# A change to a kernel

A Trainium2 kernel in Tile. Each change is traced through the code before it is run; then its result is given, and at the end why.

## The inputs

From the reference program:

~~~python
D_MODEL = 2048
BATCH = 1
SEQ = 256
DEPTH = 1
CHUNK = 64
GLA_HEADS = 4
GLA_DK = 128
GLA_DV = 256
GLA_QK = GLA_HEADS * GLA_DK
GLA_V = GLA_HEADS * GLA_DV
GLA_LORA = 16
GLA_TAU = 16.0
RWKV_HEADS = 16
RWKV_HD = 64
RWKV_W = RWKV_HEADS * RWKV_HD
DECAY_LORA = 96
AAA_LORA = 96
GATE_LORA = 256
GN_EPS = 64e-5
N_BRANCH = 2
D_FF = 5632
NORM_EPS = 1e-6
GLA_SPLITS = (GLA_QK, GLA_QK, GLA_V, GLA_V, GLA_LORA)
GLA_IN = 2 * GLA_QK + 2 * GLA_V + GLA_LORA
RWKV_SPLITS = (RWKV_W, RWKV_W, RWKV_W, DECAY_LORA, AAA_LORA, GATE_LORA)
RWKV_IN = 3 * RWKV_W + DECAY_LORA + AAA_LORA + GATE_LORA
D_IN = GLA_IN + RWKV_IN + N_BRANCH * D_MODEL
BRANCH_IN = GLA_V + RWKV_W
kernel_name = "hybrid_gla_rwkv7_macaron_block"
_first_inputs = setup_inputs
_narrow_inputs = setup_inputs
~~~

The reference program's inputs, by name, type and shape:

~~~text
x: float32 [1, 256, 2048]
ffn1_norm: float32 [1, 2048]
ffn1_wg: float32 [1, 2048, 5632]
ffn1_wu: float32 [1, 2048, 5632]
ffn1_wd: float32 [1, 5632, 2048]
mix_norm: float32 [1, 2048]
w_in: float32 [1, 2048, 10704]
gla_w_a2: float32 [1, 16, 512]
gla_b_a: float32 [1, 512]
gla_gn_w: float32 [1, 256]
rwkv_mu: float32 [1, 3520]
rwkv_w0: float32 [1, 1024]
rwkv_w_w2: float32 [1, 96, 1024]
rwkv_a0: float32 [1, 1024]
rwkv_w_a2: float32 [1, 96, 1024]
rwkv_w_g2: float32 [1, 256, 1024]
rwkv_k_k: float32 [1, 1024]
rwkv_k_a: float32 [1, 1024]
rwkv_r_k: float32 [1, 16, 64]
rwkv_lnx_w: float32 [1, 1024]
rwkv_lnx_b: float32 [1, 1024]
gate_b: float32 [1, 4096]
w_branch: float32 [1, 2048, 2048]
w_out: float32 [1, 2048, 2048]
ffn2_norm: float32 [1, 2048]
ffn2_wg: float32 [1, 2048, 5632]
ffn2_wu: float32 [1, 2048, 5632]
ffn2_wd: float32 [1, 5632, 2048]
final_norm: float32 [2048]
~~~

## The kernel

This version passes the check below.

~~~python
import math
from contextlib import ExitStack, contextmanager
import numpy as np
import concourse.bacc as bacc
import concourse.bass as bass
import concourse.tile as tile
from concourse import mybir
from concourse._compat import with_exitstack
from concourse.bass_utils import run_bass_kernel_spmd
F32 = mybir.dt.float32
F32R = mybir.dt.float32r
U8 = mybir.dt.uint8
AF = mybir.ActivationFunctionType
ALU = mybir.AluOpType
AX = mybir.AxisListType
P = 128
SEQ = 256
D = 2048
D_FF = 5632
CH = 64
NB = 512
NT = SEQ // P
EPS = 1e-6
GN_EPS = 64e-5
DECAY = math.exp(-0.5)
Q_OFF, K_OFF, V_OFF, R_OFF, A_OFF = 0, 512, 1024, 2048, 3072
RR_OFF, RK_OFF, RV_OFF, LORA_OFF, GATE_OFF = 3088, 4112, 5136, 6160, 6608
C_ID, C_ME, C_MO, C_MI, C_EYE, C_BLK, C_SCAN, C_SEL = 0, 128, 192, 256, 320, 384, 512, 1024
C_MSK = 1026
C_N = C_MSK + 12 * 64
LEVELS = (1, 2, 4, 8, 16, 32)
R_F1, R_MIX, R_F2, R_W0, R_A0, R_KK, R_KA, R_RK = 0, 16, 32, 48, 56, 64, 72, 80
R_MUR, R_MUK, R_BA, R_MUW, R_MUA, R_MUG = 88, 96, 104, 108, 109, 110
R_N = 112
def constants():
    c = np.zeros((P, C_N), np.float32)
    i = np.arange(P)
    s = i % CH
    t = np.arange(CH)
    c[:, C_ID:C_ID + P] = np.eye(P)
    strict = (s[:, None] < t[None, :]).astype(np.float32)
    low = (i < CH)[:, None]
    c[:, C_ME:C_ME + CH] = np.where(low, -strict, strict)
    c[:, C_MO:C_MO + CH] = np.where(low, strict, -strict)
    c[:, C_MI:C_MI + CH] = s[:, None] <= t[None, :]
    c[:, C_EYE:C_EYE + CH] = s[:, None] == t[None, :]
    c[:, C_BLK:C_BLK + P] = (i[:, None] // CH) == (i[None, :] // CH)
    c[:, C_SCAN:C_SCAN + 512] = (np.arange(512) % CH != 0)[None, :]
    c[:, C_SEL:C_SEL + 2] = (i[:, None] // CH) == np.arange(2)[None, :]
    for n, w in enumerate(LEVELS):
        same = (s[:, None] // (2 * w)) == (t[None, :] // (2 * w))
        row = same & ((s[:, None] // w) % 2 == 1) & ((t[None, :] // w) % 2 == 0)
        col = same & ((s[:, None] // w) % 2 == 0) & ((t[None, :] // w) % 2 == 1)
        c[:, C_MSK + 2 * n * CH:C_MSK + (2 * n + 1) * CH] = row
        c[:, C_MSK + (2 * n + 1) * CH:C_MSK + (2 * n + 2) * CH] = col
    return c
@with_exitstack
def block_kernel(ctx, tc, A, out, dbg=None):
    nc = tc.nc
    PSUM, DRAM = bass.MemoryType.PSUM, bass.MemoryType.DRAM
    const = ctx.enter_context(tc.tile_pool(name="const", bufs=1))
    actp = ctx.enter_context(tc.tile_pool(name="actp", bufs=1))
    small = ctx.enter_context(tc.tile_pool(name="small", bufs=4))
    tiny = ctx.enter_context(tc.tile_pool(name="tiny", bufs=4))
    dram = ctx.enter_context(tc.tile_pool(name="dram", bufs=1, space=DRAM))
    pmm = ctx.enter_context(tc.tile_pool(name="pmm", bufs=4, space=PSUM))
    psm = ctx.enter_context(tc.tile_pool(name="psm", bufs=4, space=PSUM))
    cnt = [0]
    def nm(s):
        cnt[0] += 1
        return f"{s}_{cnt[0]}"
    def mk(pool, shape, tag, dtype=F32, bufs=None):
        return pool.tile(shape, dtype, tag=tag, name=nm(tag), bufs=bufs)
    def h2(shape):
        return mk(small, shape, "h2")
    def tn(shape, tag, bufs=2):
        return mk(tiny, shape, tag, bufs=bufs)
    def pst(shape):
        return mk(psm, shape, "ps")
    def tap(name, ap):
        if dbg and name in dbg:
            nc.sync.dma_start(dbg[name], ap)
    @contextmanager
    def phase(name):
        with tc.tile_pool(name=name, bufs=1, reuse_waits="tile") as pool:
            yield pool
    def mm(*args, **kw):
        tc.keep_in_program_order(nc.tensor.matmul(*args, **kw))
    def tr(*args):
        tc.keep_in_program_order(nc.tensor.transpose(*args))
    now, side = [0.0], []
    def later(gen, delay=0.0):
        side.append([now[0] + delay, len(side), gen])
    def step(task):
        wait = next(task[2], None)
        if wait is None:
            side.remove(task)
        else:
            task[0] = max(task[0], now[0] - 3.0) + wait
    def tick(us):
        now[0] += us
        for task in sorted(side, key=lambda a: a[0]):
            if task[0] <= now[0]:
                step(task)
    def drain(until=None):
        while side and not (until and until()):
            step(min(side, key=lambda a: a[0]))
    cst = const.tile([P, C_MSK], F32, name="cst")
    msk = const.tile([P, 2 * len(LEVELS), CH], U8, name="msk")
    vec = const.tile([P, R_N], F32, name="vec")
    nc.sync.dma_start(cst[:, 0:P], A["c_f32"][:, 0:P])
    ident = cst[:, C_ID:C_ID + P]
    eye = cst[:, C_EYE:C_EYE + CH]
    blk = cst[:, C_BLK:C_BLK + P]
    scanm = cst[:, C_SCAN:C_SCAN + 512]
    mu = A["rwkv_mu"][0]
    vec1 = const.tile([P, 16], F32, name="vec1")
    def first_vector(row1):
        nc.scalar.dma_start(row1, A["ffn1_norm"][0].rearrange("(r c) -> r c", c=P))
        pv = pst([P, 16])
        tr(pv, row1, ident[0:16, 0:16])
        nc.vector.tensor_copy(vec1, pv)
    def vectors(rows):
        nc.gpsimd.memset(rows, 0.0)
        for r0, src in (
            (R_MIX, A["mix_norm"][0]),
            (R_F2, A["ffn2_norm"][0]),
            (R_W0, A["rwkv_w0"][0]),
            (R_A0, A["rwkv_a0"][0]),
            (R_KK, A["rwkv_k_k"][0]),
            (R_KA, A["rwkv_k_a"][0]),
            (R_RK, A["rwkv_r_k"][0].rearrange("h d -> (h d)")),
            (R_MUR, mu[0:1024]),
            (R_MUK, mu[1024:2048]),
            (R_BA, A["gla_b_a"][0]),
            (R_MUG, mu[3264:3520]),
        ):
            v = src.rearrange("(r c) -> r c", c=P)
            nc.gpsimd.dma_start(rows[r0:r0 + v.shape[0], :], v)
        nc.gpsimd.dma_start(rows[R_MUW:R_MUW + 2, 0:96], mu[3072:3264].rearrange("(r c) -> r c", c=96))
        yield 60.0
        pv = pst([P, P])
        tr(pv[:, 0:R_N], rows[0:R_N, :], ident[0:R_N, 0:R_N])
        nc.vector.tensor_copy(vec, pv[:, 0:R_N])
    def col(r, n=P):
        if r < R_MIX:
            return vec1[0:n, r:r + 1]
        return vec[0:n, r:r + 1]
    wts = ctx.enter_context(tc.tile_pool(name="wts", bufs=3))
    loads = []
    def wtiles():
        return mk(wts, [P, 2, NB], "hi", F32R), mk(wts, [P, 2, NB], "lo", F32R)
    def wload(parts, width, tiles=wtiles):
        raw = mk(wts, [P, 4, NB], "raw")
        pieces = 2 if loads else 1
        for src, off, n in parts:
            for k in range(0, 4, 4 // pieces):
                k1 = k + 4 // pieces
                nc.sync.dma_start(raw[:, k:k1, off:off + n], src[k * P:k1 * P].rearrange("(k p) n -> p k n", p=P))
        if loads:
            loads.pop(0)()
        res = []
        for h in range(2):
            hi, lo = tiles()
            src = raw[:, 2 * h:2 * h + 2, 0:width]
            with tc.high_priority():
                nc.scalar.copy(hi[:, :, 0:width], src)
                nc.vector.tensor_sub(lo[:, :, 0:width], src, hi.bitcast(F32)[:, :, 0:width])
            for k in range(2):
                res.append((hi[:, k, 0:width], lo[:, k, 0:width]))
        return res
    def linear(xhl, nk, wsrc, width=NB, ps=None, kgs=None):
        ps = ps or [mk(pmm, [P, NB], "pm") for _ in range(NT)]
        for kg in kgs or range(nk // 4):
            for j, (hi, lo) in enumerate(wload(wsrc(kg * 4 * P), width)):
                kt = 4 * kg + j
                for t in range(NT):
                    xh, xl = xhl(kt, t)
                    o = ps[t][:, 0:width]
                    mm(o, xh, hi, start=kt == 0, stop=False)
                    mm(o, xh, lo, start=False, stop=False)
                    mm(o, xl, hi, start=False, stop=kt == nk - 1)
                tick(6 * width / 2400)
        return ps
    def linear_by_rows(xhl, nk, wsrc, spare, evacuate):
        ws = []
        tiles = (wtiles() if i < 3 else spare() for i in range(nk // 2))
        for t in range(NT):
            ps = mk(pmm, [P, NB], "pm")
            for kt in range(nk):
                if kt == len(ws):
                    ws += wload(wsrc(kt * P), NB, lambda: next(tiles))
                hi, lo = ws[kt]
                xh, xl = xhl(kt, t)
                mm(ps, xh, hi, start=kt == 0, stop=False)
                mm(ps, xh, lo, start=False, stop=False)
                mm(ps, xl, hi, start=False, stop=kt == nk - 1)
            evacuate(t, ps)
    def cols(w, c0, n=NB):
        return lambda r0: [(w[r0:r0 + 4 * P, c0:c0 + n], 0, n)]
    def rsqrt(dst, ss, scale, eps):
        v = tn(list(ss.shape), "rsv")
        h = tn(list(ss.shape), "rsh")
        nc.vector.tensor_scalar(v, ss, scale, eps, ALU.mult, ALU.add)
        nc.gpsimd.memset(h, -0.5)
        nc.gpsimd.tensor_tensor(dst, v, h, ALU.pow)
    def split(hi, lo, src):
        nc.scalar.copy(hi, src)
        nc.vector.tensor_sub(lo, src, hi.bitcast(F32))
    class Normed:
        def __init__(self, x, g0):
            self.x, self.g0, self.done = x, g0, 0
            self.part = tn([P, NT, 4], "part")
            self.rinv = tn([P, NT], "rinv")
            if g0 is not None:
                self.xh = mk(actp, [P, D // P, SEQ], "xh", F32R)
                self.xl = mk(actp, [P, D // P, SEQ], "xl", F32R)
        def stats(self, c, t0=0, t1=NT):
            for t in range(t0, t1):
                sq = h2([P, NB])
                nc.scalar.activation(sq, self.x[:, t, c * NB:(c + 1) * NB], AF.Square,
                                     accum_out=self.part[:, t, c:c + 1])
            if c == 3:
                ss = tn([P, t1 - t0], "ss")
                nc.vector.tensor_reduce(ss, self.part[:, t0:t1], AX.X, ALU.add)
                rsqrt(self.rinv[:, t0:t1], ss, 1.0 / D, EPS)
        def block(self, c):
            x, xh, xl = self.x, self.xh, self.xl
            for kt in range(4 * c, 4 * c + 4, 2):
                yield 1.0
                ps = pst([P, 2, SEQ])
                for j in range(2):
                    for t in range(NT):
                        tr(ps[:, j, t * P:(t + 1) * P], x[:, t, (kt + j) * P:(kt + j + 1) * P], ident)
                for j in range(2):
                    g = col(self.g0 + kt + j)
                    nc.scalar.activation(xh[:, kt + j, :], ps[:, j, :], AF.Copy, scale=g)
                    nc.vector.scalar_tensor_tensor(
                        xl[:, kt + j, :], ps[:, j, :], g, xh.bitcast(F32)[:, kt + j, :], ALU.mult, ALU.subtract)
            self.stats(c)
            self.done += 1
        def __call__(self, kt, t):
            drain(lambda: self.done > kt // 4)
            return self.xh[:, kt, t * P:(t + 1) * P], self.xl[:, kt, t * P:(t + 1) * P]
    def transposed(srcs, hi, lo):
        for t in range(NT):
            yield 2.0
            ps = pst([P, 4, P])
            for j in range(4):
                tr(ps[:, j, :], srcs[t][:, j * P:(j + 1) * P], ident)
            split(hi[:, :, t * P:(t + 1) * P], lo[:, :, t * P:(t + 1) * P], ps)
    def of(tiles):
        def get(kt, t):
            drain(lambda: len(tiles) > kt // 4)
            hi, lo = tiles[kt // 4]
            return hi[:, kt % 4, t * P:(t + 1) * P], lo[:, kt % 4, t * P:(t + 1) * P]
        return get
    def ffn(pool, x, xT, wg, wu, wd, then, by_rows=None):
        for b0, nb in ((0, 4), (4, 4), (8, 3)):
            hid = []
            def hidden(hs):
                hi, lo = mk(pool, [P, 4, SEQ], "hid", F32R, 12), mk(pool, [P, 4, SEQ], "hid", F32R, 12)
                yield from transposed(hs, hi, lo)
                hid.append((hi, lo))
            for b in range(b0, b0 + nb):
                pg = linear(xT, 16, cols(wg, b * NB))
                pu = linear(xT, 16, cols(wu, b * NB))
                hs = []
                for t in range(NT):
                    s = h2([P, NB])
                    nc.scalar.activation(s, pg[t], AF.Silu, scale=xT.rinv[:, t:t + 1])
                    nc.vector.scalar_tensor_tensor(s, pu[t], xT.rinv[:, t:t + 1], s, ALU.mult, ALU.mult)
                    hs.append(s)
                later(hidden(hs))
            xhl = of(hid)
            for c in range(D // NB):
                w = cols(wd[b0 * NB:(b0 + nb) * NB], c * NB)
                if by_rows and b0 == 8 and c == 3:
                    def evacuate(t, ps):
                        xs = x[:, t, 3 * NB:]
                        nc.vector.scalar_tensor_tensor(xs, ps, 0.5, xs, ALU.mult, ALU.add)
                        by_rows(t)
                    def spare():
                        return [mk(pool, [P, 4, SEQ], "hid", F32R, 12).rearrange("p (k a) n -> p k (a n)", k=2) for _ in range(2)]
                    linear_by_rows(xhl, 4 * nb, w, spare, evacuate)
                    break
                pd = linear(xhl, 4 * nb, w)
                for t in range(NT):
                    xs = x[:, t, c * NB:(c + 1) * NB]
                    nc.vector.scalar_tensor_tensor(xs, pd[t], 0.5, xs, ALU.mult, ALU.add)
                if b0 == 8:
                    then(c)
    xd = dram.tile([P, NT, D], F32, name="xd")
    with phase("f1") as f1:
        x = mk(f1, [P, NT, D], "x")
        def xload(c):
            cs = slice(c * NB, (c + 1) * NB)
            for t in range(NT):
                nc.sync.dma_start(x[:, t, cs], A["x"][0, t * P:(t + 1) * P, cs])
        xload(0)
        loads.extend(lambda c=c: xload(c) for c in range(1, 4))
        first_vector(mk(f1, [16, P], "row1"))
        later(vectors(mk(f1, [P, P], "rows")))
        n1 = Normed(x, R_F1)
        for c in range(4):
            later(n1.block(c), 5.0 * c - 3.0)
        n2 = []
        def to_mixer(c):
            if not n2:
                n2.append(Normed(x, R_MIX))
            later(n2[0].block(c), 1.5)
        ffn(f1, x, n1, A["ffn1_wg"][0], A["ffn1_wu"][0], A["ffn1_wd"][0], to_mixer)
        nc.sync.dma_start(cst[:, P:C_MSK], A["c_f32"][:, P:C_MSK])
        mf = mk(f1, [P, 2 * len(LEVELS), CH], "hid", F32, 12)
        nc.gpsimd.dma_start(mf.rearrange("p a b -> p (a b)"), A["c_f32"][:, C_MSK:C_N])
        nc.vector.tensor_copy(msk, mf)
        tap("x1", x)
        nc.gpsimd.dma_start(xd, x)
        xT = n2[0]
        rinv = xT.rinv
        w_in = A["w_in"][0]
        def lora_cols(r0):
            return [(w_in[r0:r0 + 4 * P, A_OFF:A_OFF + 16], 0, 16),
                    (w_in[r0:r0 + 4 * P, LORA_OFF:LORA_OFF + 448], 16, 448)]
        lora_ps = linear(xT, 16, lora_cols, 464)
    mixer = ExitStack()
    mg = mixer.enter_context(phase("mg"))
    def ot():
        return mk(mg, [P, 4, SEQ], "ot", F32R, 6)
    def rowscaled(ps, width=NB):
        res = []
        for t in range(NT):
            s = h2([P, NB])
            nc.scalar.activation(s[:, 0:width], ps[t][:, 0:width], AF.Copy, scale=rinv[:, t:t + 1])
            res.append(s)
        return res
    def chan_major(dsts, srcs, scale=1.0):
        for t in range(NT):
            yield 2.0
            ps = pst([P, 4, P])
            for j in range(4):
                tr(ps[:, j, :], srcs[t][:, j * P:(j + 1) * P], ident)
            j = 0
            for d in dsts:
                n = d.shape[1]
                nc.scalar.mul(d[:, :, t * P:(t + 1) * P], ps[:, j:j + n, :], scale)
                j += n
    def shifted(d, p, m, n=P):
        nc.vector.tensor_sub(d[0:n, 1:SEQ], p[0:n, 0:SEQ - 1], p[0:n, 1:SEQ])
        nc.vector.tensor_scalar(d[0:n, 0:1], p[0:n, 0:1], -1.0, None, ALU.mult)
        nc.vector.scalar_tensor_tensor(p[0:n], d[0:n], m, p[0:n], ALU.mult, ALU.add)
    lora = const.tile([P, 4, SEQ], F32, name="lora")
    gla_a = tn([16, SEQ], "gla_a", 1)
    w_lo, a_lo, g_lo = lora[0:96, 0, :], lora[0:96, 1, :], lora[:, 2:4, :]
    def low_rank(tok):
        for t in range(NT):
            yield 2.0
            ps = pst([P, 4, P])
            psa = pst([P, P])
            tr(ps[0:96, 0, :], tok[t][:, 16:112], ident)
            tr(ps[0:96, 1, :], tok[t][:, 112:208], ident)
            tr(ps[:, 2, :], tok[t][:, 208:336], ident)
            tr(ps[:, 3, :], tok[t][:, 336:464], ident)
            tr(psa[0:16, :], tok[t][:, 0:16], ident)
            ts = slice(t * P, (t + 1) * P)
            nc.scalar.copy(lora[0:96, 0:2, ts], ps[0:96, 0:2, :])
            nc.scalar.copy(lora[:, 2:4, ts], ps[:, 2:4, :])
            nc.scalar.copy(gla_a[:, ts], psa[0:16, :])
        for j, (r, n) in enumerate(((R_MUW, 96), (R_MUA, 96), (R_MUG, P), (R_MUG + 1, P))):
            shifted(h2([P, SEQ]), lora[:, j, :], col(r, n), n)
        nc.scalar.activation(w_lo, w_lo, AF.Tanh)
        nc.scalar.activation(g_lo, g_lo, AF.Sigmoid)
        tap("lora", lora)
    later(low_rank(rowscaled(lora_ps, 464)))
    oglaT = []
    gpx = ExitStack()
    gp = gpx.enter_context(phase("gla"))
    def g1(shape, tag, bufs=1):
        return mk(gp, shape, tag, F32, bufs)
    gk, gq, kdec = g1([P, 4, SEQ], "gk"), g1([P, 4, SEQ], "gq"), g1([P, NT, 4, P], "kdec")
    la, mn = g1([P, 4, SEQ], "la"), g1([P, 4, SEQ], "mn")
    et, gss, gri = g1([P, 16], "et"), g1([P, 8], "gss"), g1([P, 8], "gri")
    wa2, gnw = g1([16, 512], "wa2"), g1([P, 256], "gnw")
    nc.gpsimd.dma_start(wa2, A["gla_w_a2"][0])
    nc.gpsimd.dma_start(gnw, A["gla_gn_w"][0].partition_broadcast(P))
    gv, gr, og = [], [], []
    def gla_keys(tok):
        yield from chan_major([gk], tok)
        for hp in range(2):
            yield 1.0
            ps = pst([P, 2, SEQ])
            for j in range(2):
                h = 2 * hp + j
                mm(ps[:, j, :], wa2[:, h * P:(h + 1) * P], gla_a, start=True, stop=True)
            for j in range(2):
                h = 2 * hp + j
                b = col(R_BA + h)
                nc.scalar.activation(la[:, h, :], ps[:, j, :], AF.Abs, bias=b)
                nc.vector.tensor_scalar(mn[:, h, :], ps[:, j, :], b, 0.0, ALU.add, ALU.min)
        nc.scalar.activation(la, la, AF.Exp, scale=-1.0)
        nc.vector.tensor_scalar(la, la, 1.0, None, ALU.add)
        nc.scalar.activation(la, la, AF.Ln)
        nc.vector.tensor_sub(mn, mn, la)
        for hp in range(2):
            hs = slice(2 * hp, 2 * hp + 2)
            nc.vector.tensor_tensor_scan(la[:, hs, :].rearrange("p h t -> p (h t)"), scanm,
                                         mn[:, hs, :].rearrange("p h t -> p (h t)"), 0.0, ALU.mult, ALU.add)
        cum4 = la.rearrange("p h (c s) -> p (h c) s", s=CH)
        nc.scalar.activation(et, cum4[:, :, CH - 1], AF.Exp, scale=1.0 / 16)
        mn4 = mn.rearrange("p h (c s) -> p (h c) s", s=CH)
        nc.vector.tensor_sub(mn4, cum4[:, :, CH - 1:CH].to_broadcast([P, 16, CH]), cum4)
        nc.scalar.activation(mn, mn, AF.Exp, scale=1.0 / 16)
        nc.vector.tensor_mul(gk, gk, mn)
        yield 18.0
        for t in range(NT):
            ps = pst([P, 4, P])
            for h in range(4):
                tr(ps[:, h, :], gk[:, h, t * P:(t + 1) * P], ident)
            nc.scalar.copy(kdec[:, t], ps)
            yield 1.0
    def gla_out():
        og.extend(g1([P, NT, NB], "og", 2) for _ in range(2))
        state = None
        for c in range(4):
            t, r0 = c // 2, (c % 2) * CH
            new = g1([P, 4, 256], "gst", 2)
            for hp in range(2):
                yield 1.0
                ps = pst([P, 2, 256])
                for j in range(2):
                    h = 2 * hp + j
                    mm(ps[:, j, :], kdec[r0:r0 + CH, t, h, :], gv[hp][r0:r0 + CH, t, j * 256:(j + 1) * 256],
                       start=True, stop=True)
                if state is None:
                    nc.scalar.copy(new[:, 2 * hp:2 * hp + 2, :], ps)
                else:
                    for j in range(2):
                        h = 2 * hp + j
                        nc.vector.scalar_tensor_tensor(new[:, h, :], state[:, h, :], et[:, 4 * h + c:4 * h + c + 1],
                                                       ps[:, j, :], ALU.mult, ALU.add)
            state = new
            yield 1.0
            for hp in range(2):
                yield 1.0
                ps = pst([P, 2, 256])
                for j in range(2):
                    h = 2 * hp + j
                    mm(ps[r0:r0 + CH, j, :], gq[:, h, c * CH:(c + 1) * CH], state[:, h, :], start=True, stop=True)
                nc.vector.tensor_copy(og[hp][r0:r0 + CH, t, :].rearrange("p (j v) -> p j v", j=2), ps[r0:r0 + CH])
        tap("gla_o0", og[0])
        each = [(hp, t, j, 4 * hp + 2 * t + j, slice(j * 256, (j + 1) * 256))
                for hp in range(2) for t in range(NT) for j in range(2)]
        for hp, t, j, i, cs in each:
            nc.scalar.activation(h2([P, 256]), og[hp][:, t, cs], AF.Square, accum_out=gss[:, i:i + 1])
        rsqrt(gri, gss, 1.0 / 256, EPS)
        for hp, t, j, i, cs in each:
            nc.vector.scalar_tensor_tensor(og[hp][:, t, cs], og[hp][:, t, cs], gri[:, i:i + 1], gnw, ALU.mult, ALU.mult)
        yield 4.0
        for hp in range(2):
            while len(gr) <= hp:
                yield 1.0
            nc.vector.tensor_mul(og[hp], og[hp], gr[hp])
            yield 6.0
            hi, lo = ot(), ot()
            yield from transposed([og[hp][:, t, :] for t in range(NT)], hi, lo)
            oglaT.append((hi, lo))
        tap("gla_T0", oglaT[0][0].bitcast(F32))
    later(gla_keys(rowscaled(linear(xT, 16, cols(w_in, K_OFF)))))
    later(chan_major([gq], rowscaled(linear(xT, 16, cols(w_in, Q_OFF))), 128 ** -0.5))
    for res, off, func in ((gv, V_OFF, AF.Copy), (gr, R_OFF, AF.Silu)):
        for i in range(2):
            ps = linear(xT, 16, cols(w_in, off + i * NB))
            v = g1([P, NT, NB], "gvr", 4)
            for t in range(NT):
                nc.scalar.activation(v[:, t, :], ps[t], func, scale=rinv[:, t:t + 1])
            res.append(v)
        if res is gv:
            later(gla_out(), 2.0)
    rk_ps = linear(xT, 16, cols(w_in, RK_OFF))
    drain()
    E, O = slice(0, CH), slice(CH, P)
    ROWS = (E, O)
    orwT = []
    def c4(a):
        return a.rearrange("p (c s) -> p c s", s=CH)
    def bc(a, n=4):
        return a.unsqueeze(1).to_broadcast([a.shape[0], n, a.shape[1]])
    def rt(shape, tag, bufs=2, dtype=F32):
        return mk(rw, shape, tag, dtype, bufs)
    half = []
    def rwkv_in(hh, ps=None):
        rk = [rt([P, 2, SEQ], "rkr", 6) for _ in range(2)]
        later(chan_major(rk, rowscaled(ps or linear(xT, 16, cols(w_in, RK_OFF + hh * NB)))))
        rr = [rt([P, 2, SEQ], "rkr", 6) for _ in range(2)]
        later(chan_major(rr, rowscaled(linear(xT, 16, cols(w_in, RR_OFF + hh * NB)))))
        ps = linear(xT, 16, cols(w_in, RV_OFF + hh * NB))
        rv, vp = rt([P, NT, NB], "rv"), [rt([P, NB], "vp", 2) for _ in range(NT)]
        for t in range(NT):
            nc.scalar.activation(rv[:, t, :], ps[t], AF.Copy, scale=rinv[:, t:t + 1])
        nc.vector.memset(vp[0][0:1, :], 0.0)
        for t in range(NT):
            nc.gpsimd.dma_start(vp[t][1:P, :], rv[0:P - 1, t, :])
        nc.gpsimd.dma_start(vp[1][0:1, :], rv[P - 1:P, 0, :])
        muv = rt([P, NB], "muv", 1)
        nc.gpsimd.dma_start(muv, mu[2048 + hh * NB:2048 + (hh + 1) * NB].partition_broadcast(P))
        for t in range(NT):
            nc.vector.tensor_sub(vp[t], vp[t], rv[:, t, :])
            nc.vector.tensor_mul(vp[t], vp[t], muv)
        for t in range(NT):
            nc.vector.tensor_add(rv[:, t, :], rv[:, t, :], vp[t])
        tap(f"rv{hh}", rv)
        half.append((rk, rr, rv, ot(), ot()))
    def lane(first):
        for p in range(first, 8, 2):
            while len(half) <= p // 4:
                yield 1.0
            rk, rr, rv, hi, lo = half[p // 4]
            pl = p % 4
            yield from pair(p // 4, pl, rk[pl // 2][:, pl % 2, :], rr[pl // 2][:, pl % 2, :], rv, hi, lo)
            finished.append(p)
            if all(i in finished for i in range(4 * (p // 4), 4 * (p // 4) + 4)):
                orwT.append((hi, lo))
    finished = []
    W = 1.9
    def pair(hh, pl, rk, rr, rv, hi, lo):
        p = 4 * hh + pl
        ch = slice(p * P, (p + 1) * P)
        ww, wa, wg2 = rt([96, P], "ww"), rt([96, P], "wa"), rt([P, 2, P], "wg2")
        nc.gpsimd.dma_start(ww, A["rwkv_w_w2"][0][:, ch])
        nc.gpsimd.dma_start(wa, A["rwkv_w_a2"][0][:, ch])
        nc.gpsimd.dma_start(wg2, A["rwkv_w_g2"][0][:, ch].rearrange("(k p) n -> p k n", p=P))
        lns = []
        for name in ("rwkv_lnx_w", "rwkv_lnx_b"):
            ln = rt([P, CH], name)
            v = A[name][0][ch].rearrange("(e d) -> e d", d=CH)
            for e in range(2):
                nc.gpsimd.dma_start(ln[ROWS[1 - e]], v[e, :].partition_broadcast(CH))
            lns.append(ln)
        def et_(tag):
            return rt([P, SEQ], tag, 1)
        shifted(rt([P, SEQ], "sh", 1), rk, col(R_MUK + p))
        shifted(rt([P, SEQ], "sh", 1), rr, col(R_MUR + p))
        kk, rn = et_("kk"), et_("rn")
        nc.vector.tensor_scalar(kk, rk, col(R_KK + p), None, ALU.mult)
        nc.scalar.activation(rn, kk, AF.Square)
        yield 2 * W
        ps = pst([P, 2, SEQ])
        mm(ps[:, 0, :], ww, w_lo, start=True, stop=True)
        mm(ps[:, 1, :], wa, a_lo, start=True, stop=True)
        psn = pst([P, 2, SEQ])
        mm(psn[:, 0, :], blk, rn, start=True, stop=True)
        for k in range(2):
            mm(psn[:, 1, :], wg2[:, k, :], g_lo[:, k, :], start=k == 0, stop=k == 1)
        pt, at, pi = et_("pt"), et_("at"), et_("pi")
        nc.scalar.activation(pt, ps[:, 0, :], AF.Sigmoid, bias=col(R_W0 + p))
        nc.scalar.activation(at, ps[:, 1, :], AF.Sigmoid, bias=col(R_A0 + p))
        nc.vector.tensor_scalar(rn, psn[:, 0, :], 1e-24, None, ALU.max)
        nc.scalar.activation(rn, rn, AF.Sqrt)
        gt = rt([P, SEQ], "gt")
        nc.scalar.copy(gt, psn[:, 1, :])
        nc.vector.tensor_tensor_scan(pi, scanm[:, 0:SEQ], pt, 0.0, ALU.mult, ALU.add)
        nc.vector.reciprocal(rn, rn)
        nc.scalar.activation(pt, pi, AF.Exp, scale=-DECAY)
        nc.scalar.activation(pi, pi, AF.Exp, scale=DECAY)
        pc = rt([P, 4], "pc")
        nc.vector.tensor_copy(pc, c4(pt)[:, :, CH - 1])
        nc.vector.tensor_mul(kk, kk, rn)
        up = rt([P, SEQ], "sh", 1)
        nc.vector.tensor_scalar(up, at, -1.0, col(R_KA + p), ALU.add, ALU.mult)
        nc.vector.scalar_tensor_tensor(rk, up, 1.0, rk, ALU.add, ALU.mult)
        nc.vector.tensor_mul(at, at, kk)
        nc.vector.scalar_tensor_tensor(rn, rr, col(R_RK + p), rk, ALU.mult, ALU.mult)
        tap(f"kk{p}", kk)
        tap(f"km{p}", rk)
        tap(f"pt{p}", pt)
        kr = rt([P, 4, 2, CH], "kr")
        bk = rt([P, 4, 2, CH], "bk")
        for e, r in enumerate(ROWS):
            nc.vector.tensor_mul(kr[r, :, 1 - e, :], c4(rr)[r], c4(pt)[r])
            nc.vector.tensor_mul(kr[r, :, e, 1:CH], c4(kk)[r, :, 1:CH], c4(pt)[r, :, 0:CH - 1])
            nc.vector.tensor_copy(kr[r, :, e, 0:1], c4(kk)[r, :, 0:1])
            nc.vector.tensor_mul(bk[r, :, e, :], c4(at)[r], c4(pi)[r])
            nc.vector.tensor_mul(bk[r, :, 1 - e, :], c4(rk)[r], c4(pi)[r])
        uv = rt([P, 2, 4, CH], "uv")
        for e in range(2):
            for par in range(2):
                src = rv[par * CH:(par + 1) * CH, :, pl * P + e * CH:pl * P + (e + 1) * CH]
                nc.gpsimd.dma_start(uv[ROWS[1 - e], e, :, :].rearrange("s (t r) d -> s t r d", r=2)[:, :, par, :], src)
        yield 14.5
        def quads(ps, lhs, rhs):
            for c in range(4):
                for e, r in enumerate(ROWS):
                    mm(ps[r, c, :], lhs(e, r, c), rhs(e, r, c), start=True, stop=True)
        def own(a):
            return lambda e, r, c: a[r, c, :]
        ak = rt([P, 2, 4, CH], "ak")
        lt = rt([P, 2, 4, P], "lt")
        for e, r in enumerate(ROWS):
            ps = pst([P, 4, P])
            for c in range(4):
                mm(ps[:, c, :], bk[r, c].rearrange("p a s -> p (a s)"),
                                 kr[r, c].rearrange("p a s -> p (a s)"), start=True, stop=True)
            m = (C_ME, C_MO)[e]
            ck, cr = e * CH, (1 - e) * CH
            nc.vector.tensor_mul(ak[:, e], ps[:, :, ck:ck + CH], bc(cst[:, m:m + CH]))
            nc.vector.tensor_mul(lt[:, e, :, cr:cr + CH], ps[:, :, cr:cr + CH], bc(cst[:, C_MI:C_MI + CH]))
        yield W / 2
        for e, r in enumerate(ROWS):
            ps = pst([P, 4, CH])
            for c in range(4):
                tr(ps[:, c, :], bk[r, c].rearrange("p a s -> p (a s)"), ident[r, r])
            nc.scalar.copy(lt[:, e, :, e * CH:(e + 1) * CH], ps)
        psb = pst([P, 4])
        for c in range(4):
            cs = slice(c * CH, (c + 1) * CH)
            for e, r in enumerate(ROWS):
                mm(psb[ROWS[1 - e], c:c + 1], rn[r, cs], cst[r, C_SEL + e:C_SEL + e + 1], start=True, stop=True)
        bon = rt([P, 4], "bon")
        nc.vector.tensor_copy(bon, psb)
        tap(f"bon{p}", bon)
        yield W
        wp = rt([P, 4, CH], "wp")
        ps = pst([P, 4, CH])
        quads(ps, lambda e, r, c: kr[r, c, e, :], lambda e, r, c: ident[r, r])
        nc.scalar.copy(wp, ps)
        ps = pst([P, 4, CH])
        quads(ps, lambda e, r, c: ak[ROWS[1 - e], e, c, :], lambda e, r, c: uv[ROWS[1 - e], e, c, :])
        for e, r in enumerate(ROWS):
            nc.scalar.mul(uv[r, e], ps[r], -1.0)
        xx, xt = rt([P, 4, CH], "xx"), rt([P, 4, CH], "xt")
        def lvl(n, tr, r=slice(0, P)):
            return bc(msk[r, 2 * n + tr, :])
        def nt(e, r, c):
            return ak[r, e, c, :]
        flat = "p c s -> p (c s)"
        nc.vector.tensor_copy(xt, bc(eye))
        for e, r in enumerate(ROWS):
            nc.vector.copy_predicated(xt[r], lvl(0, 1, r), ak[r, e])
        nc.vector.transpose(xx.rearrange(flat), xt.rearrange(flat))
        for n in range(1, len(LEVELS)):
            ps = pst([P, 4, CH])
            quads(ps, nt, own(xx))
            y1 = rt([P, 4, CH], "y1")
            nc.scalar.copy(y1, ps)
            yield W
            ps = pst([P, 4, CH])
            quads(ps, own(xt), own(y1))
            nc.vector.copy_predicated(xx, lvl(n, 0), ps)
            if n < len(LEVELS) - 1:
                nc.vector.transpose(xt.rearrange(flat), xx.rearrange(flat))
            yield W
        ps = pst([P, 4, P])
        quads(ps, own(xx), lambda e, r, c: lt[r, e, c, :])
        for e, r in enumerate(ROWS):
            nc.scalar.copy(lt[r, e], ps[r])
        yield W
        ps = pst([P, 4, P])
        quads(ps, own(wp), lambda e, r, c: lt[r, e, c, :])
        for e, r in enumerate(ROWS):
            nc.vector.tensor_sub(kr[r, :, e, :], bc(eye[r, :]), ps[r, :, e * CH:(e + 1) * CH])
            nc.vector.tensor_sub(kr[r, :, 1 - e, :], kr[r, :, 1 - e, :], ps[r, :, (1 - e) * CH:(2 - e) * CH])
        yl = rt([P, 4, CH], "yl")
        st = None
        for c in range(4):
            yield 2.6
            psf = [pst([P, CH]) for _ in range(2)]
            for e, r in enumerate(ROWS):
                mm(psf[e], lt[:, e, c, :], uv[:, e, c, :], start=True, stop=c == 0)
                if c:
                    mm(psf[e], kr[r, c].rearrange("p a s -> p (a s)"), st[r, :], start=False, stop=True)
            if c < 3:
                new = rt([P, CH], "st")
                for e, r in enumerate(ROWS):
                    nc.vector.tensor_scalar(new[r], psf[e][r], pc[r, c:c + 1], None, ALU.mult)
                st = new
            for e in range(2):
                o = ROWS[1 - e]
                nc.scalar.copy(yl[o, c, :], psf[e][o])
        tap(f"y{p}", yl)
        s1, s2, rs = rt([P, 4], "s1"), rt([P, 4], "s2"), rt([P, 4], "rs")
        sq = rt([P, 4, CH], "sq", 1)
        nc.vector.tensor_reduce(s1, yl, AX.X, ALU.add)
        nc.vector.tensor_scalar(s1, s1, 1.0 / CH, None, ALU.mult)
        nc.vector.tensor_sub(yl, yl, s1.unsqueeze(2).to_broadcast([P, 4, CH]))
        nc.scalar.activation(sq, yl, AF.Square)
        nc.vector.tensor_reduce(s2, sq, AX.X, ALU.add)
        rsqrt(rs, s2, 1.0 / CH, GN_EPS)
        nc.vector.tensor_mul(yl, yl, rs.unsqueeze(2).to_broadcast([P, 4, CH]))
        nc.vector.tensor_mul(yl, yl, bc(lns[0]))
        nc.vector.tensor_add(yl, yl, bc(lns[1]))
        for e in range(2):
            o = ROWS[1 - e]
            nc.vector.tensor_mul(sq[o], uv[o, e], bon[o].unsqueeze(2).to_broadcast([CH, 4, CH]))
        nc.vector.tensor_add(yl, yl, sq)
        yield 9.0
        ps = pst([P, SEQ])
        for c in range(4):
            for e, r in enumerate(ROWS):
                o = ROWS[1 - e]
                mm(ps[r, c * CH:(c + 1) * CH], yl[o, c, :], ident[o, o], start=True, stop=True)
        nc.vector.tensor_mul(gt, gt, ps)
        split(hi[:, pl, :], lo[:, pl, :], gt)
        tap(f"orw{p}", gt)
    gpx.close()
    rwx = ExitStack()
    rw = rwx.enter_context(phase("rw"))
    rwkv_in(0, rk_ps)
    later(lane(0))
    later(lane(1), 30.0)
    rwkv_in(1)
    wb = A["w_branch"][0]
    gb = A["gate_b"][0]
    md = dram.tile([6, P, NT, NB], F32, name="md")
    def gate(c0):
        ps = linear(xT, 16, cols(w_in, GATE_OFF + c0))
        b = mk(mg, [P, NB], "gb", F32, 1)
        nc.sync.dma_start(b, gb[c0:c0 + NB].partition_broadcast(P))
        s = mk(mg, [P, NT, NB], "mg", F32, 2)
        for t in range(NT):
            nc.vector.scalar_tensor_tensor(s[:, t, :], ps[t], rinv[:, t:t + 1], b, ALU.mult, ALU.add)
        nc.scalar.activation(s, s, AF.Sigmoid)
        return s
    xg, xr = of(oglaT), of(orwT)
    for j in range(4):
        s = gate(j * NB)
        ps = linear(xg, 8, cols(wb, j * NB))
        for t in range(NT):
            nc.vector.tensor_mul(s[:, t, :], s[:, t, :], ps[t])
        nc.gpsimd.dma_start(md[j], s)
    for j in range(2, 4):
        nc.gpsimd.dma_start(md[2 + j], gate(D + j * NB))
    sig2 = [gate(D + j * NB) for j in range(2)]
    def removals(j, ps, kg):
        return linear(xr, 8, cols(wb[1024:2048], j * NB), ps=ps, kgs=[kg])
    started = [removals(j, None, 0) for j in range(2)]
    drain()
    rwx.close()
    mt = mixer.enter_context(phase("mt"))
    merged = []
    def merge(j, ps):
        m = mk(mt, [P, NT, NB], "mr", F32, 2)
        nc.gpsimd.dma_start(m, md[j])
        if j < 2:
            s = sig2[j]
        else:
            s = mk(mt, [P, NT, NB], "sg", F32, 2)
            nc.gpsimd.dma_start(s, md[2 + j])
        ps = removals(j, ps or removals(j, None, 0), 1)
        for t in range(NT):
            nc.vector.tensor_mul(s[:, t, :], s[:, t, :], ps[t])
        nc.vector.tensor_add(s, s, m)
        def split_up():
            hi, lo = mk(mt, [P, 4, SEQ], "mt", F32R, 8), mk(mt, [P, 4, SEQ], "mt", F32R, 8)
            yield from transposed([s[:, t, :] for t in range(NT)], hi, lo)
            merged.append((hi, lo))
        later(split_up(), 1.5)
    for j in range(4):
        merge(j, started[j] if j < 2 else None)
    xp = ctx.enter_context(tc.tile_pool(name="xp", bufs=1, side="right", reuse_waits="tile"))
    x = mk(xp, [P, NT, D], "x2")
    nc.gpsimd.dma_start(x, xd)
    xm = of(merged)
    n3 = None
    for c in range(D // NB):
        ps = linear(xm, 16, cols(A["w_out"][0], c * NB))
        for t in range(NT):
            xs = x[:, t, c * NB:(c + 1) * NB]
            nc.vector.tensor_add(xs, xs, ps[t])
        n3 = n3 or Normed(x, R_F2)
        later(n3.block(c), 1.5)
    tap("x2", x)
    mixer.close()
    with phase("f2") as f2:
        n4 = Normed(x, None)
        fn = mk(f2, [P, D], "fn")
        nc.gpsimd.dma_start(fn, A["final_norm"].partition_broadcast(P))
        def final(c):
            n4.stats(c)
            for t in range(NT):
                xs = x[:, t, c * NB:(c + 1) * NB]
                nc.vector.tensor_mul(xs, xs, fn[:, c * NB:(c + 1) * NB])
        def rows_done(t):
            xs = x[:, t, 3 * NB:]
            n4.stats(3, t, t + 1)
            nc.vector.tensor_mul(xs, xs, fn[:, 3 * NB:])
            r = n4.rinv[:, t:t + 1]
            for c0, n in ((0, 640), (1280, 768), (640, 640)):
                cs = slice(c0, c0 + n)
                if c0 == 1280:
                    nc.scalar.activation(x[:, t, cs], x[:, t, cs], AF.Copy, scale=r)
                else:
                    nc.vector.tensor_scalar(x[:, t, cs], x[:, t, cs], r, None, ALU.mult)
                nc.sync.dma_start(out[0, t * P:(t + 1) * P, cs], x[:, t, cs])
        ffn(f2, x, n3, A["ffn2_wg"][0], A["ffn2_wu"][0], A["ffn2_wd"][0], final, rows_done)
def kernel(**inputs):
    nc = bacc.Bacc("TRN2", target_bir_lowering=False, num_devices=1)
    arrays, args = {}, {}
    given = dict(inputs, c_f32=constants())
    for name, a in given.items():
        a = np.ascontiguousarray(a)
        arrays[f"in_{name}_dram"] = a
        args[name] = nc.dram_tensor(f"in_{name}_dram", a.shape, mybir.dt.from_np(a.dtype), kind="ExternalInput").ap()
    out = nc.dram_tensor("out_0_dram", (1, SEQ, D), F32, kind="ExternalOutput").ap()
    with tile.TileContext(nc, schedule_with_timeline_sim=True) as tc:
        block_kernel(tc, args, out)
    r = run_bass_kernel_spmd(nc, [arrays], core_ids=[0])
    return r.results[0]["out_0_dram"]
~~~

## The check

Each version is built for the chip and then run in the instruction-level simulator with its race detector on. The run must end, and the outputs must be finite and agree with the reference within bounds. A version can fail by a data race, a semaphore race, a deadlock, NaN or inf, wrong values, a read of memory that it has not written, or a refusal by the build. The simulator fills memory that was never written with NaN and refuses most reads of bytes that still belong to an earlier tile. Tile gives a tile its slot at its first write; tiles of one tag take their slots in the order in which the code first writes them, while other ready work may be reordered; a deadlock over slots is found when the kernel is built.

## Change 1, to the kernel above

~~~diff
--- before.py
+++ after.py
@@ -108,15 +108,21 @@
     cst = const.tile([P, C_MSK], F32, name="cst")
     msk = const.tile([P, 2 * len(LEVELS), CH], U8, name="msk")
     vec = const.tile([P, R_N], F32, name="vec")
-    nc.sync.dma_start(cst[:, 0:P], A["c_f32"][:, 0:P])
+    nc.scalar.dma_start(cst[:, 0:P], A["c_f32"][:, 0:P])
     ident = cst[:, C_ID:C_ID + P]
     eye = cst[:, C_EYE:C_EYE + CH]
     blk = cst[:, C_BLK:C_BLK + P]
     scanm = cst[:, C_SCAN:C_SCAN + 512]
     mu = A["rwkv_mu"][0]
     vec1 = const.tile([P, 16], F32, name="vec1")
+    idle = []
+    def warm_up(n):
+        ps = pst([P, NB])
+        for _ in range(n):
+            mm(ps, idle[0][:, 0:P], idle[0], start=True, stop=True)
     def first_vector(row1):
         nc.scalar.dma_start(row1, A["ffn1_norm"][0].rearrange("(r c) -> r c", c=P))
+        warm_up(5)
         pv = pst([P, 16])
         tr(pv, row1, ident[0:16, 0:16])
         nc.vector.tensor_copy(vec1, pv)
@@ -152,20 +158,21 @@
         return mk(wts, [P, 2, NB], "hi", F32R), mk(wts, [P, 2, NB], "lo", F32R)
     def wload(parts, width, tiles=wtiles):
         raw = mk(wts, [P, 4, NB], "raw")
-        pieces = 2 if loads else 1
+        pieces = 4 if loads else 1
         for src, off, n in parts:
             for k in range(0, 4, 4 // pieces):
                 k1 = k + 4 // pieces
                 nc.sync.dma_start(raw[:, k:k1, off:off + n], src[k * P:k1 * P].rearrange("(k p) n -> p k n", p=P))
-        if loads:
-            loads.pop(0)()
+                if loads and k % 2:
+                    loads.pop(0)()
         res = []
         for h in range(2):
             hi, lo = tiles()
-            src = raw[:, 2 * h:2 * h + 2, 0:width]
-            with tc.high_priority():
-                nc.scalar.copy(hi[:, :, 0:width], src)
-                nc.vector.tensor_sub(lo[:, :, 0:width], src, hi.bitcast(F32)[:, :, 0:width])
+            for k0, k1 in ((0, 1), (1, 2)) if pieces == 4 else ((0, 2),):
+                src = raw[:, 2 * h + k0:2 * h + k1, 0:width]
+                with tc.high_priority():
+                    nc.scalar.copy(hi[:, k0:k1, 0:width], src)
+                    nc.vector.tensor_sub(lo[:, k0:k1, 0:width], src, hi.bitcast(F32)[:, k0:k1, 0:width])
             for k in range(2):
                 res.append((hi[:, k, 0:width], lo[:, k, 0:width]))
         return res
@@ -204,12 +211,21 @@
         nc.vector.tensor_scalar(v, ss, scale, eps, ALU.mult, ALU.add)
         nc.gpsimd.memset(h, -0.5)
         nc.gpsimd.tensor_tensor(dst, v, h, ALU.pow)
+    def rsqrt_near(dst, ss, scale, eps):
+        v, r, u = (tn(list(ss.shape), t) for t in ("nv", "nr", "nu"))
+        nc.vector.tensor_scalar(v, ss, scale, eps, ALU.mult, ALU.add)
+        nc.scalar.activation(u, v, AF.Sqrt)
+        nc.vector.reciprocal(r, u)
+        nc.vector.tensor_mul(u, r, v)
+        nc.vector.tensor_mul(u, u, r)
+        nc.vector.tensor_scalar(u, u, -0.5, 1.5, ALU.mult, ALU.add)
+        nc.vector.tensor_mul(dst, r, u)
     def split(hi, lo, src):
         nc.scalar.copy(hi, src)
         nc.vector.tensor_sub(lo, src, hi.bitcast(F32))
     class Normed:
-        def __init__(self, x, g0):
-            self.x, self.g0, self.done = x, g0, 0
+        def __init__(self, x, g0, first=False):
+            self.x, self.g0, self.done, self.first = x, g0, 0, first
             self.part = tn([P, NT, 4], "part")
             self.rinv = tn([P, NT], "rinv")
             if g0 is not None:
@@ -223,7 +239,8 @@
             if c == 3:
                 ss = tn([P, t1 - t0], "ss")
                 nc.vector.tensor_reduce(ss, self.part[:, t0:t1], AX.X, ALU.add)
-                rsqrt(self.rinv[:, t0:t1], ss, 1.0 / D, EPS)
+                root = rsqrt if self.g0 is not None else rsqrt_near
+                root(self.rinv[:, t0:t1], ss, 1.0 / D, EPS)
         def block(self, c):
             x, xh, xl = self.x, self.xh, self.xl
             for kt in range(4 * c, 4 * c + 4, 2):
@@ -237,10 +254,12 @@
                     nc.scalar.activation(xh[:, kt + j, :], ps[:, j, :], AF.Copy, scale=g)
                     nc.vector.scalar_tensor_tensor(
                         xl[:, kt + j, :], ps[:, j, :], g, xh.bitcast(F32)[:, kt + j, :], ALU.mult, ALU.subtract)
+                if kt == 0 and self.first:
+                    warm_up(2)
+                self.done += 0.5
             self.stats(c)
-            self.done += 1
         def __call__(self, kt, t):
-            drain(lambda: self.done > kt // 4)
+            drain(lambda: self.done > kt // 2 / 2)
             return self.xh[:, kt, t * P:(t + 1) * P], self.xl[:, kt, t * P:(t + 1) * P]
     def transposed(srcs, hi, lo):
         for t in range(NT):
@@ -293,15 +312,17 @@
     xd = dram.tile([P, NT, D], F32, name="xd")
     with phase("f1") as f1:
         x = mk(f1, [P, NT, D], "x")
+        idle.append(mk(f1, [P, NB], "idle", mybir.dt.bfloat16))
+        nc.vector.memset(idle[0], 0.0)
         def xload(c):
-            cs = slice(c * NB, (c + 1) * NB)
+            cs = slice(2 * c * P, 2 * (c + 1) * P)
             for t in range(NT):
                 nc.sync.dma_start(x[:, t, cs], A["x"][0, t * P:(t + 1) * P, cs])
         xload(0)
-        loads.extend(lambda c=c: xload(c) for c in range(1, 4))
+        loads.extend(lambda c=c: xload(c) for c in range(1, 8))
         first_vector(mk(f1, [16, P], "row1"))
         later(vectors(mk(f1, [P, P], "rows")))
-        n1 = Normed(x, R_F1)
+        n1 = Normed(x, R_F1, True)
         for c in range(4):
             later(n1.block(c), 5.0 * c - 3.0)
         n2 = []
@@ -782,15 +803,16 @@
         def rows_done(t):
             xs = x[:, t, 3 * NB:]
             n4.stats(3, t, t + 1)
-            nc.vector.tensor_mul(xs, xs, fn[:, 3 * NB:])
             r = n4.rinv[:, t:t + 1]
-            for c0, n in ((0, 640), (1280, 768), (640, 640)):
+            nc.vector.scalar_tensor_tensor(xs, xs, r, fn[:, 3 * NB:], ALU.mult, ALU.mult)
+            for c0, n in ((0, 704), (1536, 512), (704, 832)):
                 cs = slice(c0, c0 + n)
-                if c0 == 1280:
+                if c0 == 0:
                     nc.scalar.activation(x[:, t, cs], x[:, t, cs], AF.Copy, scale=r)
-                else:
+                elif c0 == 704:
                     nc.vector.tensor_scalar(x[:, t, cs], x[:, t, cs], r, None, ALU.mult)
-                nc.sync.dma_start(out[0, t * P:(t + 1) * P, cs], x[:, t, cs])
+                q = nc.scalar if c0 == 0 else nc.sync
+                q.dma_start(out[0, t * P:(t + 1) * P, cs], x[:, t, cs])
         ffn(f2, x, n3, A["ffn2_wg"][0], A["ffn2_wu"][0], A["ffn2_wd"][0], final, rows_done)
 def kernel(**inputs):
     nc = bacc.Bacc("TRN2", target_bir_lowering=False, num_devices=1)
~~~

### Trace

1. The diff, hunk by hunk.
 - `cst[:, 0:P]` is loaded on the scalar queue instead of sync.
 - New list `idle` and helper `warm_up(n)`: one `psm` tile of tag "ps" and n matmuls of `idle[0]`. It is called in `first_vector`.
 - `wload`: `pieces` becomes 4 while `loads` is non-empty. The x load pops inside the piece loop at odd k, and the hi/lo split runs per k-tile.
 - New `rsqrt_near`, tags "nv", "nr", "nu" in `tiny`.
 - `Normed`: flag `first`, `done` advanced by 0.5 per half block, and a new threshold in `__call__`. `stats` picks the root function.
 - `f1`: tile "idle" [128, 512] bf16 with a memset. `xload(c)` now moves 256 columns, and `loads` holds chunks 1 to 7.
 - `rows_done`: new slices, scales and queues.

2. Loading of the identity and warm-up. The writer of `cst[:, 0:P]` is still a DMA, now `nc.scalar.dma_start`, and HWDGE serves ACT as well as SP. Tile orders it with the transposes that read `ident`. `idle[0]` is appended and set by `nc.vector.memset(idle[0], 0.0)` before `first_vector` is called, so the matmul operands are written. Both are bf16, K = 128, M = 128, N = 512, and the fp32 output fills one 2 KiB bank. Each matmul has `start=True`, and nothing reads the result. Legal.

3. Final rows. The slices are 0:704, 704:1536 and 1536:2048, which cover 2048 columns once. Columns 1536 to 2047 get `r` and `fn` in the `scalar_tensor_tensor`, so the DMA alone suffices there. Columns 0 to 703 are scaled on ScalarE and 704 to 1535 on VectorE. `final(c)` multiplied chunks 0 to 2 by `fn` earlier. Each element gets one factor of each kind.

4. `rsqrt_near`. u = sqrt(v), r = 1/u, then r·(1.5 − 0.5·v·r²), which is one Newton step for v to the power −0.5. `v`, `u` and `r` are written before they are read. `n4` has `g0` None, so it alone takes this path. Correct.

5. Half-block counting. `drain(lambda: self.done > kt // 2 / 2)`: kt = 0 needs 0.5, kt = 2 needs 1.0, kt = 4 needs 1.5. This is right as long as the halves finish in order, which the times in step 7 show for blocks 0 and 1.

6. Pops of the x loads. `xload(0)` writes columns 0 to 255. In the first `wload`, `pieces` = 4 and k = 0, 1, 2, 3. The pop runs at k = 1 (chunk 1, columns 256 to 511) and at k = 3 (chunk 2, columns 512 to 767). The second `wload` pops chunks 3 and 4, the third 5 and 6, the fourth 7. So when the first `wload` returns, columns 0 to 767 have loads and columns 768 to 1023 have none. Before the change, `xload(0)` and one pop gave columns 0 to 1023. Does any reader need chunk 3 before the second `wload`?

7. The side tasks by hand, from `now` = 0. Block c starts at 5c − 3: −3, 2, 7, 12; `vectors` is at 0. Each matmul pass of one kt ends in `tick(6 * width / 2400)`, which is 1.28.
 - kt = 0: `__call__` drains until `done` > 0. Block 0 is stepped twice: first its `yield 1.0`, to −2, then kt 0 and 1, to −1. `done` = 0.5. The drain stops without touching block 1.
 - Tick to 1.28: block 0 (−1) handles kt 2 and 3 from chunk 1, runs `stats(0)` and ends with `done` = 1.0. `vectors` steps and moves to 60. Block 1 at 2 is not due.
 - kt = 1, tick to 2.56: block 1 steps to its first yield; time max(2, −0.44) + 1 = 3.
 - kt = 2 needs `done` > 0.5, which holds. Tick to 3.84: block 1 handles kt 4 and 5 from chunk 2, which is loaded; `done` = 1.5, time 4.
 - kt = 3, tick to 5.12: block 1 at 4 is due. It handles kt 6 and 7 with `tr(ps[:, j, t * P:(t + 1) * P], x[:, t, (kt + j) * P:(kt + j + 1) * P], ident)`, columns 768 to 1023.

8. Is chunk 3 in the program by then? `for j, (hi, lo) in enumerate(wload(wsrc(kg * 4 * P), width))` calls `wload` once per kg, and kg = 1 begins only after the tick of kt = 3. `xload(3)` is therefore written into the program after these transposes. Tile takes dependences in the order the code traces the accesses, so it makes the later DMA wait for the readers and not the readers for the DMA. The transposes read bytes that nothing has written.

9. Could a build-time refusal or an earlier tile come first? `x` has its slot already, from the write in `xload(0)`, so no missing slot stops the build. `f1` is the first phase to open, so no earlier phase's tile is seen to have held those bytes. They hold the simulator's NaN fill. The transposes carry it to `ps`, then ScalarE and VectorE to `xh` and `xl` for kt 6 and 7, and `stats(1)` squares columns 512 to 1023 into `part`, from which `rinv` is formed. Every gate and up projection of ffn1 sums over kt 6 and 7, so the NaN spreads to all columns.

10. The same gap recurs. Block 2 starts at 7: ticks at 7.68, 8.96 and 10.24 step it, and at 10.24, the end of kg = 1, it reads chunk 5, which the third `wload` would pop. Block 3 is stepped at 12.80, 14.08 and 15.36 and reads chunk 7 before the fourth `wload`. So the fault is not a single chance of timing; the offsets are fixed in the code.

11. The per-k split in `wload` closes: `hi[:, k0:k1, 0:width]` and `raw[:, 2 * h + k0:2 * h + k1, 0:width]` agree in shape, and k0 = 0, 1 covers both rows of each half. The added SBUF is 1 KiB in `f1` plus a few small `tiny` slots, which is small.

12. Weighing. The reads of chunks 3, 5 and 7 ahead of their loads are certain on every schedule, because trace order fixes them. The root is a read of unwritten bytes in an otherwise allocated and written tile. Since the simulator fills such bytes with NaN rather than refusing them, the expected first symptom is NaN in the transposed activations and on to the output; a report naming the unwritten read itself is the second possibility. No other hunk shows a fault.

Verdict before the run: it produces NaN or inf (chance of passing: 4 in 100).

### Result

The version read memory that it had not written, or went out of bounds.

~~~text
RuntimeError: Attempt to read data for sbuf tensor x_1_87 (id: 10) accessed memory that's partially uninitialized
~~~

## Trying a fix

Steps 6 to 8 found it: `x_1_87` is the tile `x`, first name of `mk`, and "partially uninitialized" fits `stats(1)` of block 1, which squares columns 512 to 1023 while chunk 3, columns 768 to 1023, is not yet loaded. Popping at every piece traces chunks 1 to 4, then 5 to 7, before their readers.

~~~diff
--- before.py
+++ after.py
@@ -164,5 +164,5 @@
                 k1 = k + 4 // pieces
                 nc.sync.dma_start(raw[:, k:k1, off:off + n], src[k * P:k1 * P].rearrange("(k p) n -> p k n", p=P))
-                if loads and k % 2:
+                if loads:
                     loads.pop(0)()
         res = []
~~~

The first `wload` now traces chunks 1 to 4 and the second 5 to 7, so block 1 at kg 0, block 2 at kg 1 and block 3 at kg 2 find all their columns loaded. The four-piece split stays, and `loads` is empty before the second call's last piece. No tile or byte is added. The remaining risk is a fault hidden so far in the warm-up matmuls, the half-block count or the final rows; none shows in the code. Chance of passing: 90 in 100.

The patched version passed the check.

The run confirms that the chunks now precede their readers; the patched version was not run on a chip. The patch cures the fault by placing the loads earlier in the program, so that Tile makes the transposes wait for them. "The four-piece split stays" is false in part: `pieces = 4 if loads else 1` gives four pieces to two `wload` calls, where the failing version had four. That part and the wider spacing of x loads are given up. The warm-up, `rsqrt_near` and final rows were never run alone.

## Why change 1 failed

Most reads of part of a tile need a write of those same bytes earlier in program order; that other columns are written does not help. The rule comes from the message and the code. In the first kernel, 512-column chunks and one pop per `wload` gave columns 0 to 1023 before block 1. By the code, a chip would transpose whatever bytes SBUF held there (not run).

The trace in hindsight. The cause was found, but the forecast named the wrong first symptom. Steps 6 to 8 decided it, and they hold.

Step 12 is false: "the simulator fills such bytes with NaN rather than refusing them", and so "the expected first symptom is NaN". The simulator refused a read of such bytes, so the spread of NaN that step 9 follows was never reached.

Step 10 recounts correctly: chunk 5 is read at 10.24 before the third `wload`, chunk 7 at 15.36 before the fourth. The patched version has neither gap, since its second `wload` ends with all chunks popped. It passed with the warm-up, `rsqrt_near` and final-row changes in place.

To carry over. When a change makes load chunks smaller or moves them into a weight-load loop, list the columns each call has loaded and compare them, tick by tick, with the columns the side tasks read before the next call.
